# A change to a kernel

A Trainium2 kernel in raw Bass. Each change is traced through the code before it is run; then its result is given, and at the end why.

## The inputs

From the reference program:

~~~python
D_MODEL = 1024
BATCH = 1
SEQ = 256
DEPTH = 2
CHUNK = 64
N_MEM = 256
N_BRANCH = 5
BRANCH_WIDTH = D_MODEL // 2
N_HEADS = 4
HEAD_DIM = BRANCH_WIDTH // N_HEADS
SB_BLOCK = 128
GMLP_BLOCK = 128
GM_GROUPS = 4
CONV_WIDTH = 4
ROPE_BASE = 10000.0
EPS = 1e-6
_first_inputs = first_inputs
_narrow_inputs = first_inputs
XA_HEADS = 4
XA_HD = D_MODEL // XA_HEADS
W_A = D_MODEL
H_A = 8
HD_A = W_A // H_A
CONV_A = 4
C_RG = 8.0
W_B = D_MODEL // 2
POOL_WINDOWS = (2, 4, 8, 16)
G_B = len(POOL_WINDOWS)
HD_B = W_B // G_B
IN_AB = 2 * W_A + W_B
OUT_AB = W_A + W_B
CONV_C = 31
D_FF = 3 * D_MODEL
CONV_F = 3
N_EVEN = (DEPTH + 1) // 2
N_ODD = DEPTH // 2
_drawn_inputs = setup_inputs
def setup_inputs(seed=0):
    out = dict(first_inputs(seed))
    for name, value in second_inputs(seed + 1).items():
        if name != "x":
            out[name + "_2"] = value
    return out
def setup_inputs(seed=0):
    import zlib
    import numpy as np
    out = dict(_drawn_inputs(seed))
    spreads = {}
    factors = {'ab_norm_2': 6.898,
     'a_conv_b_2': 4.79,
     'a_gate_x_b_2': 8.0,
     'a_gate_a_b_2': 8.0,
     'b_group_b_2': 8.0,
     'c_norm_2': 25.709,
     'c_b_pw1_2': 47.451,
     'c_dw_b_2': 36.162,
     'c_ln_g_2': 33.012,
     'c_ln_b_2': 64.0,
     'c_b_pw2_2': 52.904,
     'xa_norm_2': 8.0,
     'xa_mem_norm_2': 8.0,
     'f_norm_2': 4.029,
     'f_dw_b_2': 8.0,
     'final_norm_2': 7.738}
    for name, (base, spread) in spreads.items():
        noise = np.random.default_rng([zlib.crc32(name.encode()), seed]).standard_normal(out[name].shape)
        drawn = base * np.exp(spread * noise) if base else spread * noise
        out[name] = jnp.asarray(drawn.astype(out[name].dtype))
    for name, factor in factors.items():
        out[name] = (out[name] * factor).astype(out[name].dtype)
    return out
~~~

## The kernel

This version passes the check below. Parts that the changes do not touch are left out, as marked.

~~~python
import concourse.bass as bass
import numpy as np
from concourse import mybir
from contextlib import ExitStack
F32 = mybir.dt.float32
F32R = mybir.dt.float32r
I32 = mybir.dt.int32
ACT = mybir.ActivationFunctionType
ALU = mybir.AluOpType
AX = mybir.AxisListType
P = 128
S, D = 256, 1024
NT, KD = S // P, D // P
DEPTH = 2
W = D // 2
# ... lines 16 to 18 left out
RAW = 8
# ... lines 20 to 32 left out
C_ID, C_TRI, C_LKM, C_NB, C_MLN, C_GMM = 0, 128, 256, 640, 1024, 1152
C_DEC, C_INV, C_ONE = 1280, 2304, 2368
# ... lines 35 to 40 left out
    for at, inner, valid, other in ((C_LKM, -1.0, 0.0, -1.0), (C_NB, 0.0, -BIG, 0.0)):
# ... lines 42 to 48 left out
        at = C_DEC + 2 * P * h
# ... lines 50 to 57 left out
class Count:
    def __init__(self, known, now):
        self.known, self.marks, self.n, self.now = known, {}, 0, now
        self.split = 0
        self.unit = 0
# ... lines 63 to 67 left out
    def __call__(self, *names):
        self.n += 1
        for name in names:
# ... lines 71 to 73 left out
            self.marks["unit", self.stage, name] = self.unit
        return 1
    def at(self, name, stage=None):
        return self.known[stage or self.stage, name] if self.known else 1
    def split_at(self, name, stage=None):
        return self.known["split", stage or self.stage, name] if self.known else 0
    def unit_at(self, name, stage=None):
        return self.known["unit", stage or self.stage, name] if self.known else 0
    def has(self, name, stage):
        return self.known is not None and (stage, name) in self.known
def build(nc, A, out, known):
    kn = known or [None] * 4
    now = [None]
    PC, SC, VC, GC = (Count(kn[i], now) for i in range(4))
    ctx = ExitStack()
    with ctx:
        def sb(name, shape, dt=F32):
            return ctx.enter_context(nc.sbuf_tensor(name, shape, dt))
        def sem(name):
            return ctx.enter_context(nc.semaphore(name))
# ... lines 94 to 98 left out
        with nc.sbuf_tensor("weights_lo", [P, RAW, 1024], F32R) as low_of_raw:
            w_lo = low_of_raw
        raw = sb("weights_raw", [P, RAW, 1024])
# ... lines 102 to 104 left out
        arena = sb("arena", [P, 24, 1024])
# ... lines 106 to 108 left out
        wsT = sb("spatial_weights", [P, 4, P])
# ... lines 110 to 122 left out
        epsc = st[:, 10, 0:1]
        mem_rstd = [st[:, 11, t:t + 1] for t in range(NT)]
        ps = [ctx.enter_context(nc.psum_tensor(f"bank{i}", [P, 512], F32)) for i in range(BANKS)]
        pe_done, act_done, vec_done, pool_done = (sem(n) for n in ("pe_done", "act_done", "vec_done", "pool_done"))
        raw_full = [sem(f"raw{i}_full") for i in range(RAW)]
        hi_done, lo_done = sem("hi_done"), sem("lo_done")
        ident_in, const_in, x0_in, x1_in, mem_in = (sem(n) for n in ("ident_in", "const_in", "x0_in", "x1_in", "mem_in"))
# ... lines 130 to 135 stand in the diff
            return arena[:, i:i + n, :].rearrange("p a n -> p (a n)")
        def tok(i):
            return arena[:, i, :].rearrange("p (t n) -> p t n", t=NT)
        def tok4(i):
            return arena[:, i, :].rearrange("p (t h n) -> p t h n", t=NT, h=H)
        def feat(i, n=1):
            return sec(i, n).rearrange("p (j s) -> p j s", s=S)
# ... lines 143 to 146 left out
        def con(at, n=P):
# ... lines 148 to 152 left out
        ident, ones = con(C_ID), con(C_ONE)
        junk = wsT[:, :, :].rearrange("p g q -> p (g q)")
# ... lines 155 to 165 left out
        def four(*names):
            return [(n, i) for n in names for i in range(4)]
        def pick(name, *at):
            return [(name, i) for i in at]
        CONV_PE = (4, 5, 6, 7)
        CONV_DVE, CONV_POOL = ((0, 1), (2,)), 3
# ... lines 172 to 184 stand in the diff
        ORDER = {}
        for l in range(DEPTH):
            ORDER[f"L{l}"] = (four("mk") + (two("mv") if l == 0 else []) + four("hT") + four("sbq") + four("sbk") + pick("mlif", 0)
                              + two("sbv") + two("sbz") + pick("mrs", 0) + (two("mv") if l else []) + four("sbs") + four("mlq") + four("mlk") + four("sbw") + two("mlv")
                              + pick("mle", 0) + four("mld") + two("sby", "mlo", "mlz") + four("mls") + two("rtq", "rtk") + four("mly")
                              + two("rtv", "rtz", "gmu", "gmv", "rqT", "rkT", "gmz") + four("rts")
                              + four("xaq") + two("rty", "xaz", "gmy") + four("xas") + GATES(0) + four("xap")
                              + GATES(1) + two("xay") + GATES(2) + GATES(3) + two("yT4") + four("gate4", "up4") + pick("mgT", 0, 1) + pick("o", 0, 1) + pick("mgT", 2, 3) + pick("o", 2, 3))
            ORDER[f"X{l}"] = (pick("v", 2, 3) + four("hT", "q") + pick("q", 4, 5) + pick("s", 0, 1) + pick("q", 6, 7) + pick("p", 0, 1) + pick("s", 2, 3) + pick("oT", 0, 1)
                              + pick("p", 2, 3) + pick("o", 0, 1) + pick("oT", 2, 3) + pick("o", 2, 3))
            ORDER[f"F{l}"] = ((pick("k", 0, 1) if l == 0 else []) + four("hT") + (pick("k", 2, 3) if l == 0 else []) + four("o")
                              + [g for j in range(6) for g in four(f"g{j}", f"u{j}")])
# ... lines 197 to 203 stand in the diff
        last, touched, held = {}, [0] * BANKS, set()
        for stage in ("L0", "L1", "AB", "X0", "F0", "C", "X1", "F1"):
            for name, i in ORDER[stage]:
                if name in HELD:
                    b = PLACE[stage, HELD[name], i]
                    held.discard(b)
                else:
# ... lines 211 to 215 left out
                    if name in HELD.values() or (stage[0] == "X" and name == "v") or (stage, name) == ("C", "y"):
                        held.add(b)
                    if (stage, name, i) == ("C", "v", 0):
# ... lines 219 to 226 left out
        def ahead(C, i):
            if C.stage == "L0":
                return (2, 2, 3, 3)[i]
            return 2 + {"L1": 1, "AB": 1, "X0": 1, "X1": 1, "F0": 2, "C": 2}.get(C.stage, 0)
        def bank(C, name, i=0):
            return ps[PLACE[C.stage, name, i]]
# ... lines 233 to 236 left out
        def weight_order():
            got = []
            def kmaj(name, lead):
                ap = A[name]
# ... lines 241 to 256 left out
            def plain(ap):
                got.append((False, ap))
# ... lines 259 to 264 left out
            for l in range(DEPTH):
# ... lines 266 to 268 left out
                else:
                    got.extend((True, A["first_units"][:, n]) for n in range(4))
# ... lines 271 to 286 left out
            def heads(name):
                return A[name][0].rearrange("h i j -> i h j")
# ... lines 289 to 293 left out
            plain(heads("b_group_w_2"))
            plain(heads("a_gate_a_w_2"))
            plain(heads("a_gate_x_w_2"))
# ... lines 297 to 302 left out
            for l in range(DEPTH):
# ... lines 304 to 310 left out
                    if j < 6:
                        for c in (j * W, (6 + j) * W):
                            halved("f_w_up_2", (l,), c)
                    if j:
                        chunk("f_w_down_2", (l,), j - 1)
                if l == 0:
                    halved("xa_wk_2", (1,), W)
# ... lines 318 to 325 stand in the diff
                    col("xa_wv_2", (1,), W, (0, 1, 2))
            return got
        UNITS = weight_order()
        SPLITS = [n for n, (s, _) in enumerate(UNITS) if s]
        NTH = {n: q for q, n in enumerate(SPLITS)}
        def width(n):
            src = UNITS[n][1]
# ... lines 333 to 335 left out
        def gate_columns(n):
            return raw[:, n % RAW, 0:KD * 2 * H].rearrange("p (k c m) -> p k c m", k=KD, c=2)
        def splitter(C, emit):
            def up_to(n):
                while C.split < min(n, len(SPLITS)):
                    emit(C.split, SPLITS[C.split])
                    C.split += 1
            def for_tile(name, i, stage=None):
                n, u = PC.split_at((name, i), stage), PC.unit_at((name, i), stage)
                while 0 < n < len(SPLITS) and SPLITS[n] < u + RAW - 2 and (n < SPLIT or SPLITS[n - SPLIT] < u - 1):
                    n += 1
                up_to(n)
            def past(name, i, more, stage=None):
                if known:
                    up_to(PC.split_at((name, i), stage) + more)
# ... lines 351 to 353 left out
        def _(sp):
            def mem_piece(i):
                k0, k1 = MEM_PIECES[i]
                a, b = (C_MEM + k0 * S if i else 0), C_MEM + k1 * S
                sp.dma_start(first_rows[:, a:b], A["memT"][:, a:b]).then_inc(memT_in[i], 16)
            mem_piece(0)
            for n, (split, src) in enumerate(UNITS):
                r = n % RAW
                if n == 0:
                    dst = raw[:, 0, 0:W].rearrange("p (k m) -> p k m", k=2)
                    sp.dma_start(dst, src[:, 0:2, :]).then_inc(first_in, 16)
                    mem_piece(1)
                    dst = raw[:, 0, W:2 * W].rearrange("p (k m) -> p k m", k=2)
                    sp.dma_start(dst, src[:, 2:4, :]).then_inc(raw_full[0], 16)
                    continue
                if n == 1:
                    sp.wait_ge(memT_in[0], 16)
                if n == 2:
                    sp.wait_ge(first_in, 16)
                    mem_piece(2)
                    sp.wait_ge(raw_full[0], 16)
                if n == 3:
                    sp.wait_ge(raw_full[1], 16)
                if n == 4:
                    sp.wait_ge(memT_in[2], 16)
                if n == 6:
                    for t, s in enumerate((x0_in, x1_in)):
                        sp.dma_start(xs[:, t, :], A["x"][0][t * P:(t + 1) * P, :]).then_inc(s, 16)
                    sp.dma_start(cst[:, 0:P], A["constants"][:, 0:P]).then_inc(ident_in, 16)
                if n == 5:
# ... lines 384 to 389 stand in the diff
                dst = raw[:, r, 0:k * m].rearrange("p (k m) -> p k m", k=k)
                if m < 64:
                    with nc.allow_non_contiguous_dma(reason="eight gate columns"):
                        sp.dma_start(dst, src).then_inc(raw_full[r], 16)
                else:
                    sp.dma_start(dst, src).then_inc(raw_full[r], 16)
            sp.wait_ge(vec_done, VC.at("final0", "end"))
            sp.dma_start(out[0][0:P, :], rows_of(0)[:, 0, :]).then_inc(out_done, 16)
            sp.wait_ge(act_done, SC.at("half", "end"))
            sp.dma_start(out[0][P:S, 0:W], rows_of(0)[:, 1, 0:W]).then_inc(out_done, 16)
            sp.wait_ge(vec_done, VC.at("final1", "end"))
            sp.dma_start(out[0][P:S, W:D], rows_of(0)[:, 1, W:D]).then_inc(out_done, 16)
            sp.wait_ge(out_done, 48)
        @block.gpsimd
        def _(pool):
            GC.enter("L0")
            nc.gpsimd.memset(epsc, EPS).then_inc(pool_done, GC("eps"))
            with nc.allow_non_contiguous_dma(reason="one position per partition"):
                pool.dma_start(pos_i[:, :], A["positions"][0].rearrange("(t p) -> p t", p=P)).then_inc(pos_in, 16)
            for n, name in enumerate(("b_igate", "b_fgate")):
                for l in range(DEPTH):
                    with nc.allow_non_contiguous_dma(reason="one bias per partition"):
                        pool.dma_start(bif[32 * n:32 * n + H, l:l + 1], A[name][l].rearrange("(h a) -> h a", a=1)).then_inc(bif_in, 16)
            def layer_rows(l):
                for name, o, n in (("norm_post", 0, D), ("gm_ln_g", D, W), ("gm_ln_b", D + W, W)):
                    pool.dma_start(brow[:, o:o + n], A[name][l].rearrange("(a n) -> a n", a=1).to_broadcast([P, n]))\
                        .then_inc(brow_in, 16)
            for l in range(DEPTH):
                GC.enter(f"L{l}")
                if l == 0:
                    pool.wait_ge(pe_done, PC.at(("mv", 1)))
                    pool.dma_start(arena[:, 6:8, :], A["mem"][0].rearrange("(t p) d -> p t d", p=P)).then_inc(mem_in, 16)
                if l:
                    pool.wait_ge(pe_done, PC.at(("up4", 3), "L0"))
                    pool.dma_start(arena[:, 17:19, :], A["mem_2"][0].rearrange("(t p) d -> p t d", p=P)).then_inc(mem2_in, 16)
                    pool.wait_ge(act_done, SC.at("n_hi7", "L0"))
                    pool.wait_ge(vec_done, VC.at("n_lo3", "L0"))
                    pool.dma_start(first_rows[:, C_MEM:], A["mem_2T"]).then_inc(mem2T_in, 16)
                    pool.wait_ge(vec_done, VC.at("res", "L0"))
                    layer_rows(1)
                pool.wait_ge(pe_done, PC.at(("hT", 3)))
                nc.gpsimd.memset(stab.bitcast(F32), 0.0).then_inc(pool_done, GC("stab0"))
                if l == 0:
                    pool.dma_start(cols2[:, :], A["columns_2"]).then_inc(cols2_in, 16)
                    pool.wait_ge(pe_done, PC.at(("sbv", 1)))
# ... lines 435 to 437 left out
                pool.dma_start(wsT[:, :, :], A["gm_wsT"][l]).then_inc(ws_in, 16)
                nc.gpsimd.tensor_tensor(sec(10), sec(10), sec(9), ALU.mult).then_inc(pool_done, GC("mloz"))
            pool.wait_ge(pe_done, PC.at(("up4", 3), "L1"))
            pool.dma_start(sec(17), A["windows"]).then_inc(win_in, 16)
            pool.wait_ge(vec_done, VC.at("res", "L1"))
            pool.dma_start(brow[:, 0:D], A["c_b_pw2_2"].to_broadcast([P, D])).then_inc(brow_in, 16)
            pool.dma_start(brow[:, D:2 * D], A["final_norm_2"].rearrange("(a d) -> a d", a=1).to_broadcast([P, D]))\
                .then_inc(brow_in, 16)
# ... lines 446 to 476 stand in the diff
                    .then_inc(pool_done, GC(f"added{n}", *([f"dw{ft}"] if d == 30 else [])))
                pool.wait_ge(pool_done, GC.n)
            pool.wait_ge(brow_in, 8 * 16)
            pool.wait_ge(vec_done, VC.at("xn11"))
            for t in range(NT):
                nc.gpsimd.tensor_tensor(xs[:, t, :], xs[:, t, :], brow[:, 0:D], ALU.add).then_inc(pool_done, GC(f"bias{t}"))
        @block.scalar
        def _(act):
            def link(ins, *names):
                ins.then_inc(act_done, SC(*names))
                act.wait_ge(act_done, SC.n)
            def emit(q, n):
                if n == 0:
                    act.wait_ge(first_in, 16)
                    nc.scalar.activation(w_hi[:, 0, 0:W], raw[:, 0, 0:W], ACT.Copy).then_inc(first_hi, 1)
                    act.wait_ge(raw_full[0], 16)
                    nc.scalar.activation(w_hi[:, 0, W:2 * W], raw[:, 0, W:2 * W], ACT.Copy).then_inc(hi_done, 1)
                    return
                act.wait_ge(raw_full[n % RAW], 16 * (n // RAW + 1))
                if q >= SPLIT:
                    act.wait_ge(pe_done, PC.at(SPLITS[q - SPLIT], "unit"))
                w = width(n)
                if w < W:
                    nc.scalar.activation(spread(w_hi[:, q % SPLIT, :], 0), gate_columns(n), ACT.Copy).then_inc(hi_done, 1)
                    return
                nc.scalar.activation(w_hi[:, q % SPLIT, 0:w], raw[:, n % RAW, 0:w], ACT.Copy).then_inc(hi_done, 1)
            up_to, for_tile, past = splitter(SC, emit)
            def filled(name, i=0, more=None):
                if more is None:
                    for_tile(name, i)
                else:
                    past(name, i, more)
                act.wait_ge(pe_done, PC.at((name, i)))
                return bank(SC, name, i)
# ... lines 511 to 513 left out
            def copy(dst, name, i, func=ACT.Copy, *marks, view=None, **kw):
                b = filled(name, i)
                link(nc.scalar.activation(dst, (view(b) if view else b[:, :]), func, **kw), ("free", name, i), *marks)
            def claim(name, i):
                stage, *tile = BEFORE[SC.stage, name, i]
                key = ("free", *tile)
                if VC.has(key, stage):
                    act.wait_ge(vec_done, VC.at(key, stage))
                return bank(SC, name, i)
            def part(dst, name, i, *marks):
                link(nc.scalar.activation(dst, halves(filled(name, i)), ACT.Copy), *marks)
# ... lines 525 to 558 left out
            def gains(col, c):
                for i in range(4):
                    b = halves(filled("hT", i, ahead(SC, i)))
                    for j in range(2):
                        k = 2 * i + j
                        link(nc.scalar.activation(h_hi[:, k, :], b[:, j, :], ACT.Copy, scale=c[:, col + k:col + k + 1]),
                             f"h_hi{k}")
            def mem_gains(dst, col, c, of):
                act.wait_ge(vec_done, after_vec("memn", of))
                for k in range(KD):
                    link(nc.scalar.activation(dst[0][:, k, :], memT[:, k, :], ACT.Copy, scale=c[:, col + k:col + k + 1]),
# ... lines 570 to 574 left out
            def layer(l):
                SC.enter(f"L{l}")
                if l == 0:
# ... lines 578 to 581 left out
                    for k in range(2, KD):
# ... lines 583 to 586 left out
                        link(nc.scalar.activation(hi[:, k, :], memT[:, k, :], ACT.Copy, scale=cols[:, 8 + k:9 + k]), f"m_hi{k}")
                    up_to(5)
                    act.wait_ge(pool_done, GC.at("eps"))
# ... lines 590 to 596 left out
                    for t in range(NT):
                        b = filled("mv", t, 2)
                        link(nc.scalar.activation(tok(5)[:, t, :], b[:, :], ACT.Copy), ("free", "mv", t), f"mv{t}")
# ... lines 600 to 604 left out
                for f in range(4):
                    b = filled("sbq", f)
                    link(nc.scalar.activation(feat(0)[:, f, :], b[:, 0:S], ACT.Copy, scale=HD ** -0.5), f"sbq.part{f}")
# ... lines 608 to 615 left out
                if l == 0:
                    for t in range(NT):
                        link(nc.scalar.activation(tok(5)[:, t, :], tok(5)[:, t, :], ACT.Copy, scale=mem_rstd[t]), f"mvs{t}")
                for t in range(NT):
                    copy(tok(2)[:, t, :], "sbv", t, ACT.Copy, f"sbv{t}")
# ... lines 621 to 683 left out
                def head_norm(name):
                    log_exp_table()
                    act.wait_ge(vec_done, after_vec(name + ".cen"))
                    act.wait_ge(pool_done, GC.at("mloz"))
# ... lines 688 to 716 left out
                def gates(b):
# ... lines 718 to 722 left out
                    elif b == 0:
                        act.wait_ge(pool_done, GC.at("mloz"))
# ... lines 725 to 745 left out
                for i in range(4):
                    n, t = divmod(i, 2)
# ... lines 748 to 765 left out
            for name, s, c in (("ga", 16, COL_AB + 56), ("gx", 8, COL_AB + 48)):
                for i in range(4):
                    b = halves(filled(name, i))
                    for j in range(2):
                        ft = 2 * i + j
                        link(nc.scalar.activation(feat(s, 2)[:, ft, :], b[:, j, :], ACT.Sigmoid, bias=cols2[:, c + ft:c + ft + 1]),
                             *([("free", name, i), f"{name}{i}"] if j else []))
# ... lines 773 to 786 left out
            for i in range(2):
                copy(v[:, i, 0:512], "v", i, ACT.Copy)
            for n in range(2):
                act.wait_ge(vec_done, after_vec(f"ya{n}"))
                link(nc.scalar.activation(h_hi[:, 4 * n:4 * n + 4, :], feat(10 + n), ACT.Copy), f"ya{n}hi")
            def cross(l):
                SC.enter(f"X{l}")
                v = rows_of(20 if l == 0 else 14)
                next_norm("AB" if l == 0 else "C")
# ... lines 796 to 798 left out
                def soft(h):
                    act.wait_ge(vec_done, after_vec(f"max{h}"))
                    b = filled("s", h)
                    for t in range(NT):
                        link(nc.scalar.activation(pr[:, h * 512 + t * S:h * 512 + (t + 1) * S], b[:, t * S:(t + 1) * S], ACT.Exp,
                                                  scale=1.0 / 16, bias=st[:, 4, 2 * h + t:2 * h + t + 1],
                                                  accum_out=st[:, 5, 2 * h + t:2 * h + t + 1]),
                             *([("free", "s", h), f"e{h}"] if t else []))
# ... lines 807 to 809 left out
                for h in range(2):
                    copy(sec(8, 2)[:, h * 512:(h + 1) * 512], "p", h, ACT.Copy, f"pT{h}")
                soft(2)
                soft(3)
                for i in range(2, 4):
                    copy(v[:, i - 2, 512:1024], "v", i, ACT.Copy)
                for h in range(2):
                    part(h_hi[:, 2 * h:2 * h + 2, :], "oT", h, f"oT{h}hi")
                for h in range(2, 4):
                    copy(sec(8, 2)[:, h * 512:(h + 1) * 512], "p", h, ACT.Copy, f"pT{h}")
# ... lines 820 to 823 left out
            def ffn(l):
# ... lines 825 to 830 left out
                def high(j):
                    act.wait_ge(vec_done, after_vec(f"h{j}"))
                    link(nc.scalar.activation(F_HL[j % 2][0], feat(j % 2), ACT.Copy), f"h{j}hi")
# ... lines 834 to 849 left out
            SC.enter("C")
# ... lines 851 to 854 left out
            def products(first, end):
                for n in range(first, end):
                    ft, d = TAPS[n]
                    if n >= RING:
                        act.wait_ge(pool_done, GC.at(f"added{n - RING}"))
                    c = w0 + 8 * (30 - d) + ft
                    nc.scalar.activation(product(n), feat(2, 2)[:, ft, 0:S - d], ACT.Identity, scale=cols2[:, c:c + 1])\
                        .then_inc(act_done, SC(f"product{n}"))
            for q in range(4):
                b = halves(filled("cb", q))
                for j in range(2):
                    ft = 2 * q + j
                    c = COL_C + 16 + ft
                    link(nc.scalar.activation(feat(0, 2)[:, ft, :], b[:, j, :], ACT.Sigmoid, bias=cols2[:, c:c + 1]),
                         *([("free", "cb", q), f"cb{q}"] if j else []))
                for_tile("ca", q)
                if q == 2:
                    products(4, 14)
                for ft in ((0, 1), (2, 3), (), ())[q]:
                    act.wait_ge(vec_done, after_vec(f"glu{ft}"))
                    out = feat(16, 2)[:, ft, :]
                    for i, pair in enumerate(CONV_DVE):
                        if ft in pair:
                            out = halves(claim("y", i))[:, pair.index(ft), :]
                    link(nc.scalar.activation(out, feat(2, 2)[:, ft, :], ACT.Identity, scale=cols2[:, w0 + 240 + ft:w0 + 241 + ft],
                                              bias=cols2[:, COL_C + 24 + ft:COL_C + 25 + ft]), f"tap{ft}")
# ... lines 881 to 890 stand in the diff
                        y = feat(16, 2)[32 * g:32 * g + 32, ft, :].rearrange("p (n j) -> p j n", j=4)[:, j, :]
                        nc.scalar.activation(y, b[32 * j:32 * j + 32, 64 * g:64 * g + 64], ACT.Identity,
                                             bias=cols2[32 * j:32 * j + 32, c:c + 1])\
                            .then_inc(act_done, SC(*([("free", "cv", ft), f"cv{ft}"] if (g, j) == (3, 3) else [])))
            log_exp_table()
            for u in range(4):
                act.wait_ge(vec_done, after_vec(f"cen{u}"))
# ... lines 898 to 907 left out
            for i in range(2):
                copy(v[:, i, 0:512], "v", i, ACT.Copy)
            cross(1)
            ffn(1)
            SC.enter("end")
            next_norm("F1")
            act.wait_ge(vec_done, after_vec("gained", "F1"))
            link(nc.scalar.activation(rows_of(0)[:, 1, 0:W], rows_of(0)[:, 1, 0:W], ACT.Copy, scale=st[:, 1, 1:2]), "half")
            up_to(len(SPLITS))
        @block.vector
        def _(dve):
            def link(ins, *names):
                ins.then_inc(vec_done, VC(*names))
                dve.wait_ge(vec_done, VC.n)
            tt, ts, stt = nc.vector.tensor_tensor, nc.vector.tensor_scalar, nc.vector.scalar_tensor_tensor
            def emit(q, n):
# ... lines 924 to 931 left out
                tt(w_lo[:, n % RAW, 0:w], raw[:, n % RAW, 0:w], w_hi[:, q % SPLIT, 0:w].bitcast(F32), ALU.subtract)\
                    .then_inc(lo_done, 1)
            up_to, for_tile, past = splitter(VC, emit)
            def filled(name, i=0, more=None):
                if more is None:
                    for_tile(name, i)
                else:
                    past(name, i, more)
                dve.wait_ge(pe_done, PC.at((name, i)))
                return bank(VC, name, i)
# ... lines 942 to 948 left out
            def normalise(src, dst, name, mark):
                for t in range(NT):
                    dve.wait_ge(act_done, after_act(f"{name}.rstd{t}"))
                    if t and mark == "xn":
                        for n in range(2):
                            at = slice(n * 512, (n + 1) * 512)
                            link(ts(dst[:, t, at], src[:, t, at], st[:, 1, t:t + 1], None, ALU.mult), f"xn1{n}")
                    else:
                        link(ts(dst[:, t, :], src[:, t, :], st[:, 1, t:t + 1], None, ALU.mult), f"{mark}{t}")
            def whole_norm(src, dst, name, mark, based=False):
# ... lines 959 to 961 left out
                normalise(src, dst, name, mark)
            def low_part(col, c):
                for i in range(4):
                    b = halves(filled("hT", i, ahead(VC, i)))
                    for j in range(2):
                        k = 2 * i + j
                        dve.wait_ge(act_done, after_act(f"h_hi{k | 1}"))
                        link(stt(h_lo[:, k, :], b[:, j, :], c[:, col + k:col + k + 1], h_hi[:, k, :].bitcast(F32),
                                 ALU.mult, ALU.subtract), *([("free", "hT", i), "h_lo%d" % i] if j else []))
            def both(dst, name, f, more=None):
                b = filled(name, f, more)[:, :].rearrange("p (n s) -> p s n", n=2)
                link(nc.vector.tensor_reduce(dst, b, AX.X, ALU.add), ("free", name, f), f"{name}sum{f}")
            def all_of(dst, name, at, more=None):
                for f in at:
                    both(dst[:, f, :], name, f, more)
            def mem_low(dst, col, c):
                for k in range(KD):
                    dve.wait_ge(act_done, after_act(f"n_hi{k}"))
                    link(stt(dst[1][:, k, :], memT[:, k, :], c[:, col + k:col + k + 1], dst[0][:, k, :].bitcast(F32),
                             ALU.mult, ALU.subtract), *([f"n_lo{k // 2}"] if k % 2 else []))
            def low_of_bank(name, i, hi, lo, waits, *marks):
                b = halves(filled(name, i, 4 if name == "mgT" and i < 2 else None))
                dve.wait_ge(act_done, act_mark(waits) if name == "mgT" and i < 2 else after_act(waits))
                link(tt(lo, b, hi.bitcast(F32), ALU.subtract), ("free", name, i), *marks)
# ... lines 986 to 1012 left out
            def residual(then):
                for n, t in pieces("X"):
                    if n and not t:
                        for i in range(NT):
                            base("h", i, then)
                        if then == "end":
# ... lines 1019 to 1021 left out
                    link(tt(xv, b[:, :], xv, ALU.add), ("free", "o", 2 * n + t), f"res{n}{t}")
            def layer(l):
# ... lines 1024 to 1065 left out
                dve.wait_ge(pool_done, GC.at("stab0"))
# ... lines 1067 to 1159 left out
                dve.wait_ge(pool_done, GC.at("mloz"))
# ... lines 1161 to 1185 left out
                    link(nc.vector.tensor_copy(tok(22)[:, t, :], b[:, :]), ("free", "rty", t))
# ... lines 1187 to 1276 left out
            for d in range(4):
                w = 2 ** d
                dst = feat(13 + d % 2)
# ... lines 1280 to 1393 left out
            def glu(i):
                b = halves(filled("ca", i))
                dve.wait_ge(act_done, after_act(f"cb{i}"))
# ... lines 1397 to 1402 left out
            def taps(i, between):
                acc = halves(bank(VC, "y", i))
                dve.wait_ge(act_done, after_act(f"tap{CONV_DVE[i][-1]}"))
                for d in range(1, 31):
                    between(d)
                    for j, ft in enumerate(CONV_DVE[i]):
                        c = w0 + 8 * (30 - d) + ft
                        dst = y[:, ft, d:S] if d == 30 else acc[:, j, d:S]
# ... lines 1411 to 1414 left out
                    link(nc.vector.tensor_copy(y[:, ft, 0:30], acc[:, j, 0:30]), f"dw{ft}", *([("free", "y", i)] if j == len(CONV_DVE[i]) - 1 else []))
# ... lines 1416 to 1431 left out
            dve.wait_ge(act_done, after_act(f"cv{CONV_PE[-1]}"))
            dve.wait_ge(pool_done, GC.at(f"dw{CONV_POOL}"))
# ... lines 1434 to 1447 left out
            dve.wait_ge(pool_done, GC.at("bias1"))
# ... lines 1449 to 1457 left out
        def _(pe):
            mm = nc.tensor.matmul
            at = [0]
            ALL = (0, 1, 2, 3)
            def begin(name, i=0):
                before = BEFORE[PC.stage, name, i]
                if before is not None:
                    stage, *tile = before
                    key = ("free", *tile)
                    if SC.has(key, stage):
                        pe.wait_ge(act_done, SC.at(key, stage))
                    elif VC.has(key, stage):
                        pe.wait_ge(vec_done, VC.at(key, stage))
                    else:
                        assert known is None, before
                return bank(PC, name, i)
            def end(ins, name, i=0):
                ins.then_inc(pe_done, PC((name, i)))
            def unit(k, m, high=False):
                n = at[0]
                at[0] += 1
                PC.unit = at[0]
                assert width(n) == k * m
                shape = "p (k m) -> p k m"
                if n not in NTH:
                    pe.wait_ge(raw_full[n % RAW], 16 * (n // RAW + 1))
                    return raw[:, n % RAW, 0:k * m].rearrange(shape, k=k)
                q = NTH[n]
                PC.split += 1
                if high:
                    if n:
                        pe.wait_ge(hi_done, q + 1)
                else:
                    pe.wait_ge(lo_done, q + 1)
                return [x[:, i, 0:k * m].rearrange(shape, k=k) for x, i in ((w_hi, q % SPLIT), (w_lo, n % RAW))]
            def low_half():
                pe.wait_ge(lo_done, PC.split)
# ... lines 1495 to 1498 left out
            def used(ins, *names):
                ins.then_inc(pe_done, PC(*names))
                PC.marks["unit", at[0] - 1] = PC.n
# ... lines 1502 to 1649 left out
            def layer(l):
# ... lines 1651 to 1706 left out
                for h in range(H):
# ... lines 1708 to 1712 left out
                    end(mm(diagonals, ident_r[:, :], mask_r.unsqueeze(1).to_broadcast([P, 2, P]), start=False, stop=True,
                           skip_group_check=True), "mld", h)
# ... lines 1715 to 1755 left out
                pe.wait_ge(vec_done, VC.at("wsT"))
# ... lines 1757 to 1830 left out
            for i in range(2):
                b = halves(begin("pl", i))
                for j in range(2):
                    ins = mm(b[:, j, :], w[:, 2 * i + j, :], feat(16)[:, 2 * i + j, :], start=True, stop=True)
                if i == 0:
                    end(ins, "pl", i)
            used(ins, ("pl", 1))
            for name in ("ga", "gx"):
                w = unit(8, P)
                for i in range(4):
                    pe.wait_ge(vec_done, VC.at(f"xr{i}"))
                    b = halves(begin(name, i))
                    for j in range(2):
                        ins = mm(b[:, j, :], w[:, 2 * i + j, :], feat(2, 2)[:, 2 * i + j, :], start=True, stop=True)
                    if i < 3:
                        end(ins, name, i)
                used(ins, (name, 3))
# ... lines 1848 to 1858 left out
            def cross(l):
                PC.enter(f"X{l}")
# ... lines 1861 to 1865 left out
                def logits(h):
                    b = halves(begin("s", h))
                    for t in range(NT):
                        for d in range(2):
                            ins = mm(b[:, t, :], q[:, 2 * h + d, t * P:(t + 1) * P], k[:, 2 * h + d, :], start=d == 0, stop=d == 1)
                    end(ins, "s", h)
                def p_T(h):
                    pe.wait_ge(vec_done, VC.at(f"pn{h}"))
                    b = halves(begin("p", h))
                    for m in range(2):
                        for t in range(NT):
                            o = h * 512 + t * S + m * P
                            ins = nc.tensor.transpose(b[:, m, t * P:(t + 1) * P], sec(2, 2)[:, o:o + P], ident)
                    end(ins, "p", h)
                def values(h):
                    pe.wait_ge(act_done, SC.at(f"pT{h}"))
                    b = halves(begin("oT", h))
                    for d in range(2):
                        for m in range(2):
                            c = h * 256 + d * P
                            ins = mm(b[:, d, :], v[:, m, c:c + P], sec(8, 2)[:, h * 512 + m * S:h * 512 + (m + 1) * S],
                                     start=m == 0, stop=m == 1)
                    end(ins, "oT", h)
# ... lines 1889 to 1911 left out
            def ffn(l):
                PC.enter(f"F{l}")
# ... lines 1914 to 1931 left out
            PC.enter("C")
# ... lines 1933 to 1935 left out
            def proj_Q(name, q, staged=False):
                b = halves(begin(name, q))
                def tile(u, kk, j, n, wp, sp_):
                    return mm(b[:, j, :], wp[:, kk, j * P:(j + 1) * P], sp_[:, 4 * u + kk, :],
                              start=u == 0 and kk == 0 and n == 0 and j == 0, stop=u == 1 and kk == 3 and n == 2,
                              skip_group_check=True)
                for u in range(2):
                    w = unit(4, S, high=staged)
# ... lines 1944 to 1959 left out
                    used(ins, *([(name, q)] if u else []))
            mean = []
            def mu(*tiles):
                for k in tiles:
                    if not mean:
                        mean.append(begin("mu", 0))
                    if k == CONV_POOL:
                        pe.wait_ge(pool_done, GC.at(f"dw{k}"))
                    elif k in CONV_PE:
                        pe.wait_ge(act_done, SC.at(f"cv{k}"))
                    else:
                        pe.wait_ge(vec_done, VC.at(f"dw{k}"))
                    ins = mm(mean[0][:, 0:S], ones, feat(16, 2)[:, k, :], start=k == 0, stop=k == CONV_PE[-1])
                    if k == CONV_PE[-1]:
                        end(ins, "mu", 0)
# ... lines 1975 to 2004 stand in the diff
                pe.wait_ge(act_done, SC.at(f"sq{k // 2}"))
                ins = mm(b[:, 0:S], ones, feat(10, 2)[:, k, :], start=k == 0, stop=k == KD - 1)
            end(ins, "var", 0)
            proj_T("v", 0, src=M_HL["X"], us=(2, 3), first=False)
            for n in range(2):
                proj_T("o", 2 * n, **({} if n else dict(hi=(vec_done, lambda k: VC.at(f"c_hi{k // 2}")), lo=lambda u: VC.at(f"c_lo{u}"))))
            cross(1)
            ffn(1)
            assert at[0] == len(UNITS)
    return [C.marks for C in (PC, SC, VC, GC)]
# ... lines 2015 to 2020 left out
_LAID = ["conv_phases", "memT", "first_units", "mem_2T", "columns_2", "gm_wsT", "constants", "windows"]
# ... lines 2022 to 2027 left out
def conv_phases(np, w):
# ... lines 2029 to 2031 left out
    for lag in range(9):
        for i in range(4):
            for j in range(4):
                d = 4 * lag + j - i
                if 0 <= d <= 30:
                    got[i, c, :, :, lag, j, c] = np.transpose(taps[30 - d], (2, 0, 1))
    return got.reshape(P, 4 * 4 * 9 * P)
def laid_out(np, inputs):
    I = inputs
# ... lines 2041 to 2049 left out
    got = {"conv_phases": conv_phases(np, I["c_dw_w_2"][0]), "memT": np.concatenate([columns(np, first + [np.zeros((C_MEM - 52 * DEPTH, P), np.float32)]), feature_major(np, I["mem"][0])], 1), "mem_2T": feature_major(np, I["mem_2"][0]),
# ... lines 2051 to 2053 left out
def kernel(**inputs):
# ... lines 2055 to 2060 left out
    known, before = None, ()
    while known != before:
        before = known
        nc = _bacc.Bacc("TRN2", target_bir_lowering=False, num_devices=1, dynamic_dma_scratch_size=4096)
        A = {n: nc.dram_tensor(f"in_{n}_dram", arrays[f"in_{n}_dram"].shape,
# ... lines 2066 to 2068 left out
        known = build(nc, A, out, known)
    r = _run(nc, [arrays], core_ids=[0])
    return r.results[0]["out_0_dram"]
~~~

## The check

Each version is built for the chip and then run in the instruction-level simulator with its race detector on. The run must end, and the outputs must be finite and agree with the reference within bounds. A version can fail by a data race, a semaphore race, a deadlock, NaN or inf, wrong values, a read of memory that it has not written, or a refusal by the build. The simulator fills memory that was never written with NaN and refuses most reads of bytes that still belong to an earlier tile.

## Change 1, to the kernel above

~~~diff
--- before.py
+++ after.py
@@ -130,6 +130,7 @@
         pos_in, bif_in, cols2_in, mem2_in = (sem(n) for n in ("pos_in", "bif_in", "cols2_in", "mem2_in"))
         brow_in, win_in, ws_in, out_done = (sem(n) for n in ("brow_in", "win_in", "ws_in", "out_done"))
         phase_in = [sem(f"phase{i}_in") for i in range(2)]
+        later_in = [[sem(f"phase{i}_{g}_in") for g in range(4)] for i in (2, 3)]
         memT_in = [sem(f"memT{i}_in") for i in range(3)]
         mem2T_in, first_in, first_hi = (sem(n) for n in ("mem2T_in", "first_in", "first_hi"))
         def sec(i, n=1):
@@ -172,13 +173,15 @@
         TAPS = [(CONV_POOL, d) for d in range(1, 31)]
         RING = 6
         LAGS, HALO = 9, 8
-        RESIDENT = {4: (sec(18, 4), sec(14)[:, 0:512]), 5: (sec(8, 4), sec(14)[:, 512:1024])}
+        AREA = {4: (sec(18, 4), sec(14)[:, 0:512]), 5: (sec(8, 4), sec(14)[:, 512:1024])}
         def phases(ft):
             at = {4: 0, 5: 288, 6: 576}.get(ft)
             t = sec(23)[:, 512:800] if at is None else sec(15)[:, at:at + 288]
             return t.rearrange("p (g n) -> p g n", g=4)
-        def resident(ft, n):
-            return RESIDENT[ft][n // 32][:, n % 32 * P:(n % 32 + 1) * P]
+        def moved(g, i):
+            return wsT[:, g, 96 - 32 * i:P]
+        def phase_matrix(ft, n):
+            return AREA[4 + ft % 2][n // 32][:, n % 32 * P:(n % 32 + 1) * P]
         def product(n):
             return feat(22, 2)[:, n % RING, TAPS[n][1]:S]
         GATES = lambda b: two(f"yT{b}") + four(f"gate{b}", f"up{b}")
@@ -197,7 +200,7 @@
         ORDER["AB"] = (four("k", "hT", "pu", "rec") + pick("k", 4, 5, 6, 7) + two("pl")
                        + four("ga", "gx", "gate") + pick("v", 0, 1) + four("o"))
         ORDER["C"] = (pick("k", 4, 5) + four("hT") + pick("k", 6, 7) + pick("cb", 0) + pick("ca", 0) + pick("y", 0) + pick("cb", 1) + pick("ca", 1)
-                      + pick("cb", 2) + pick("ca", 2) + pick("y", 1) + pick("cb", 3) + pick("ca", 3) + pick("cv", *CONV_PE)
+                      + pick("cb", 2) + pick("ca", 2) + pick("y", 1) + pick("cb", 3) + pick("ca", 3) + pick("dl", 4, 5) + pick("cv", 4) + pick("dl", 6, 7) + pick("cv", 5, 6, 7)
                       + pick("mu", 0) + pick("v", 0, 1) + pick("var", 0) + four("o"))
         HELD = {"sbw": "sbs"}
         PLACE, BEFORE = {}, {}
@@ -318,8 +321,6 @@
                     for q in range(4):
                         quarter("c_w_pw1_2", (0,), D + q * S)
                         quarter("c_w_pw1_2", (0,), q * S)
-                    for n in range(9):
-                        plain(A["conv_phases"][:, 9216 + 1024 * n:9216 + 1024 * (n + 1)].rearrange("p (k m) -> p k m", k=8))
                     col("xa_wv_2", (1,), 0)
                     for c in (0, 1):
                         col("c_w_pw2_2", (0,), c * W)
@@ -384,6 +385,17 @@
                     sp.wait_ge(raw_full[2], 16)
                 if n == 11:
                     sp.dma_start(cst[:, P:C_ALL], A["constants"][:, P:C_ALL]).then_inc(const_in, 16)
+                if n == PC.unit_at(("ca", 3), "C") + RAW:
+                    for i in range(2):
+                        for g in range(4):
+                            sp.wait_ge(pe_done, PC.at(("group", 4 + i, g), "C"))
+                            o = 4608 * (2 + i) + 9 * P * g
+                            if g < 3:
+                                sp.dma_start(AREA[4 + i][0][:, 9 * P * g:9 * P * (g + 1)], A["conv_phases"][:, o:o + 9 * P])\
+                                    .then_inc(later_in[i][g], 16)
+                                continue
+                            sp.dma_start(AREA[4 + i][0][:, 27 * P:32 * P], A["conv_phases"][:, o:o + 5 * P]).then_inc(later_in[i][g], 16)
+                            sp.dma_start(AREA[4 + i][1], A["conv_phases"][:, o + 5 * P:o + 9 * P]).then_inc(later_in[i][g], 16)
                 if n >= RAW:
                     sp.wait_ge(pe_done, PC.at(n - RAW, "unit"))
                 k, m = src.shape[1], src.shape[2]
@@ -446,31 +458,24 @@
             GC.enter("C")
             pool.wait_ge(pe_done, PC.at(("oT", 3), "X0"))
             def phase_weights(n, ft):
-                for dst, a, b in zip(RESIDENT[ft], (0, 4096), (4096, 4608)):
+                for dst, a, b in zip(AREA[ft], (0, 4096), (4096, 4608)):
                     pool.dma_start(dst, A["conv_phases"][:, 4608 * n + a:4608 * n + b]).then_inc(phase_in[n], 16)
-            def deal(ft):
-                pool.wait_ge(vec_done, VC.at(f"glu{ft}"))
-                for g in range(4):
-                    for i in range(4):
-                        src = feat(2, 2)[32 * g:32 * g + 32, ft, :].rearrange("p (n i) -> p i n", i=4)[:, i, :]
-                        nc.gpsimd.tensor_copy(phases(ft)[32 * i:32 * i + 32, g, HALO:HALO + 64], src)\
-                            .then_inc(pool_done, GC(*([f"dealt{ft}"] if (g, i) == (3, 3) else [])))
-                        pool.wait_ge(pool_done, GC.n)
             phase_weights(0, 4)
             pool.wait_ge(pe_done, PC.at(("o", 3), "F0"))
             phase_weights(1, 5)
             pool.wait_ge(pe_done, PC.at(("hT", 3)))
             for ft in CONV_PE:
                 nc.gpsimd.memset(phases(ft)[:, :, 0:HALO], 0.0).then_inc(pool_done, GC())
+            nc.gpsimd.memset(wsT[:, :, :], 0.0).then_inc(pool_done, GC())
+            pool.wait_ge(pool_done, GC.n)
+            for g in range(4):
+                q = slice(32 * g, 32 * g + 32)
+                nc.gpsimd.tensor_copy(wsT[q, g, 96:P], ident[q, q])\
+                    .then_inc(pool_done, GC(*(["moves"] if g == 3 else [])))
+                pool.wait_ge(pool_done, GC.n)
             for n, (ft, d) in enumerate(TAPS):
                 if n == 0:
                     pool.wait_ge(act_done, SC.at(f"tap{CONV_POOL}"))
-                if n == 12:
-                    deal(4)
-                    deal(5)
-                if n == 18:
-                    deal(6)
-                    deal(7)
                 pool.wait_ge(act_done, SC.at(f"product{n}"))
                 y = feat(16, 2)[:, ft, d:S]
                 nc.gpsimd.tensor_tensor(y, y, product(n), ALU.add)\
@@ -881,10 +886,21 @@
                 if q in (1, 2):
                     products(*((0, 4) if q == 1 else (14, 18)))
             past("ca", 3, SPLIT)
-            products(18, 30)
+            def dealt(ft):
+                act.wait_ge(pe_done, PC.at(("dl", ft)))
+                b = bank(SC, "dl", ft)
+                link(nc.scalar.activation(phases(ft)[:, :, HALO:HALO + 64], b[:, 0:S].rearrange("p (g n) -> p g n", g=4), ACT.Copy),
+                     ("free", "dl", ft), f"dealt{ft}")
+            dealt(4)
+            dealt(5)
+            products(18, 22)
+            dealt(6)
+            dealt(7)
+            products(22, 30)
             v = rows_of(14)
             for n, ft in enumerate(CONV_PE):
-                b = filled("cv", ft)
+                act.wait_ge(pe_done, PC.at(("cv", ft)))
+                b = bank(SC, "cv", ft)
                 for g in range(4):
                     for j in range(4):
                         c = COL_PH + 4 * n + g
@@ -1975,30 +1991,36 @@
             for q in range(4):
                 proj_Q("cb", q, staged=q == 0)
                 proj_Q("ca", q)
-            w = None
+            pe.wait_ge(pool_done, GC.at("moves"))
+            def deal(ft):
+                pe.wait_ge(vec_done, VC.at(f"glu{ft}"))
+                b = begin("dl", ft)
+                x = feat(2, 2)[:, ft, :].rearrange("p (n i) -> p i n", i=4)
+                for g in range(4):
+                    for i in (3, 2, 1, 0):
+                        ins = mm(b[0:32 * i + 32, 64 * g:64 * g + 64], moved(g, i), x[:, i, :], start=i == 3, stop=i == 0,
+                                 skip_group_check=True)
+                end(ins, "dl", ft)
+            deal(4)
+            deal(5)
             for n, ft in enumerate(CONV_PE):
-                pe.wait_ge(pool_done, GC.at(f"dealt{ft}"))
-                if ft in RESIDENT:
+                if ft == 5:
+                    deal(6)
+                    deal(7)
+                if ft == 7:
+                    mu(0, 1, 4)
+                pe.wait_ge(act_done, SC.at(f"dealt{ft}"))
+                if n < 2:
                     pe.wait_ge(phase_in[n], 32)
                 b = begin("cv", ft)
-                for m in range(4 * LAGS):
-                    g, lag = divmod(m, LAGS)
-                    if ft in RESIDENT:
-                        mat = resident(ft, m)
-                    else:
-                        o = (4 * LAGS * (n - 2) + m) % 8
-                        if o == 0:
-                            w = unit(8, P)
-                        mat = w[:, o, :]
-                    ins = mm(b[:, 64 * g:64 * g + 64], mat, phases(ft)[:, g, HALO - lag:HALO - lag + 64], start=lag == 0,
-                             stop=lag == LAGS - 1)
-                    if ft not in RESIDENT and o == 7 and m < 4 * LAGS - 1:
-                        used(ins)
-                if ft in RESIDENT or o != 7:
-                    end(ins, "cv", ft)
-                else:
-                    used(ins, ("cv", ft))
-            mu(0, 1, 2, 3, 4, 5, 6, 7)
+                for g in range(4):
+                    if n >= 2:
+                        pe.wait_ge(later_in[n - 2][g], 16 if g < 3 else 32)
+                    for lag in range(LAGS):
+                        ins = mm(b[:, 64 * g:64 * g + 64], phase_matrix(ft, LAGS * g + lag), phases(ft)[:, g, HALO - lag:HALO - lag + 64],
+                                 start=lag == 0, stop=lag == LAGS - 1)
+                    ins.then_inc(pe_done, PC(*([("group", ft, g)] if n < 2 else []), *([("cv", ft)] if g == 3 else [])))
+            mu(5, 2, 3, 6, 7)
             proj_T("v", 0, src=M_HL["X"], us=(0, 1), last=False)
             b = begin("var", 0)
             for k in range(KD):
~~~

### Trace

1. Hunks in order.
- `later_in`: 2×4 new semaphores, `phase2_0_in` to `phase3_3_in`.
- `RESIDENT` becomes `AREA`; new `moved(g, i)` on `wsT`, and `phase_matrix`.
- `ORDER["C"]`: PSUM tiles `dl` 4 to 7 around `cv`.
- `weight_order`: nine plain conv units removed.
- SP: at `n == PC.unit_at(("ca", 3), "C") + RAW`, ten DMAs into AREA 4 and 5.
- Pool: `deal` removed; `wsT` zeroed and four 32×32 identities copied in, mark `moves`.
- ACT: `dealt(ft)` copies `dl` banks to `phases`; `cv` loses its `for_tile`.
- PE: deals by matmul, `cv` from AREA, `mu` split in two calls.

2. Is the deal arithmetically right? `wsT[32g+r, g, 96+r] = 1`, all else 0. `moved(g, i)` is columns 96-32i to 127, so 32, 64, 96 or 128 wide. Column 96+r becomes output partition 32i+r. Hence `out[32i+r, 64g+n] = x[32g+r, i, n]` = feat at 4n+i, exactly the removed copy `phases[32i.., g, HALO+n]`. Widths agree: `b[0:32*i+32]`. For i=3 the shape is 128×64, for i=0 it is 32×64.

3. Written bits. For g=0, i=3 has start and writes all four quadrants. Then i=2 adds to partitions 0-95, i=1 to 0-63, i=0 to 0-31; the added values are zeros except in its own quadrant. The next g starts in the same bank and clears bits of columns 0-63, but not data, as the Trainium skill's PSUM page states, and those columns are finished. Does the stop on only 32 partitions matter? `last_mm` has no effect on the chip by that page, and `skip_group_check=True` is given. Sound.

4. Who fills `wsT` first? Pool memsets all of it, `pool.wait_ge(pool_done, GC.n)`, then copies with a wait after each. Source and target partitions are the same 32. `pe.wait_ge(pool_done, GC.at("moves"))` precedes `deal(4)`; the halo memsets were counted earlier and waited too, so the columns 0:8 read by `cv` are covered. Pool reads `ident` after `("hT", 3)` on PE, which transposes with it.

5. `junk` is the same memory as `wsT`. Could a norm write it during stage C? Its uses are in left-out lines. Stage C's opening norm precedes `hT`, on which Pool waits; the following norm needs `o` results, and PE issues those after `dl` 7. Nothing printed puts a use between.

6. `phases` bytes. ft 4, 5, 6 are in section 15 at 0, 288, 576 (end 864); ft 7 is in section 23 at 512:800. The product ring uses 6×256 = 1536 elements, that is section 22 and 23[0:512]; disjoint. `dealt` writes 4×64 from `b[:, 0:S]`, into columns 8:72 of each 72. PE waits `dealt{ft}` on `act_done`, and `link` increments it on the activation itself. The lost Pool wait on `glu{ft}` is replaced by `pe.wait_ge(vec_done, VC.at(f"glu{ft}"))`, which guards the new reader of `feat(2, 2)`.

7. DMA ranges. g=0: o=9216 (i=0), 1152 columns into AREA[4][0][0:1152]. g=2: into 2304:3456. g=3: 27P:32P is 640 columns from o, then 512 columns from o+640 to o+1152 into AREA[4][1]. For i=1, g=3 the end is 4608·3+3456+1152 = 18432, the full width. `phase_matrix(6, 35)` reads AREA[4][1] at 3P:4P, and ft 7 picks AREA[5]. Correct.

8. Overwrite and arrival. Group g's matrices 9g to 9g+8 are replaced after `("group", 4+i, g)`, incremented by the last lag's matmul; matmuls complete in order. Readers wait 16 for g<3 and 32 for g=3, each on its own semaphore with one or two DMAs, full totals only. No partial count is used.

9. Does anything else write AREA late, now that it lives until `cv` 7? `sq` goes to `feat(10, 2)`, sections 10 and 11, after `cen`, which needs `mu`, which stops on tile 7 after `cv` 7. `v` goes to sections 14 and 15 [0:512] after `("v", i)` on PE, also later. Other vector writers are left out.

10. Weight stream. Let U be the unit count after `ca` 3. The removed nine units carried 72 matrices = 2·36, and PE no longer calls `unit` in `cv`, so `assert at[0] == len(UNITS)` balances. SP has loaded up to U+7 (needing unit U-1, the last of `ca` 3) before it stops for groups. Unit U+8 would need unit U anyway, consumed after `cv`. No `used` mark is missing. In the first build `known` is None, so n=8 matches and `at` gives 1; harmless.

11. Can the split emission hang? ACT's `past("ca", 3, SPLIT)` asks for SPLIT more split units, U to U+SPLIT-1, each freed by an already consumed split. SPLIT's value is left out; it must be at most 8. Raw, low weights and arena alone take 160 KiB, so with the other tensors w_hi at 4 KiB a slot cannot have more than about ten, and `RAW - 2` with `SPLITS[n - SPLIT] < u - 1` reads as a smaller ring. DVE's `for_tile` at `mu` reaches Q+RAW-2, the same as before, while `v` 0's first half takes two.

12. Cycles. PE: dl4, dl5, cv4, dl6, dl7, cv5, cv6, mu part, cv7. ACT: dealt 4, 5, products 18-21, dealt 6, 7, products 22-29, cv 4. Products wait on Pool adds, which wait on earlier products only. dl6 stands behind cv4, which needs dealt4, issued before. SP's group-4 waits come before group-5 ones, and cv6 needs only the former. No loop.

13. `mu` begins before `cv` 7 although ordered after it. With y0 and y1 held, six banks remain if BANKS is 8: cv4 to cv7 take four different ones counting dl between, and `mu` follows cv4's bank in least-recent order. Its `free` key comes from ACT's cv4 evacuation, independent of cv7. The mean starts on k=0 and stops on k=7; order 0,1,4,5,2,3,6,7 covers all eight. Each k has its wait.

14. Weighing. No failure was found. The riskiest access is the AREA refill under `cv`, closed by `sp.wait_ge(pe_done, PC.at(("group", 4 + i, g), "C"))` and by the `later_in` waits. Residual risk lies in unseen `junk` uses, SPLIT and bank placement. The forecast is a pass.

Verdict before the run: it passes the check (chance of passing: 82 in 100).

### Result

The version passed the check. It also gave the right result on a Trainium2 chip.

## Why change 1 passed

A near version failed with a data race:

~~~text
RaceCondition: Single-core race (core 0)
WRITE(arena) without proper synchronization with prior op WRITE(arena) which is Pool instruction #39, but this WRITE is only synchronized with Pool instructions through #27.
Prior Instruction I-1265 :  PL Memset out=[dt.float32@arena_set+22784:[[24576, 128], [1, 608]]] mode=Const constant=0  update:S[pool_done]++1
Current Instruction I-4259 : ACT Activation out=[dt.float32@arena_set+22786:[[24576, 128], [1, 254]]] in=[dt.float32@arena_set+2816:[[24576, 128], [1, 254]], 0, dt.float32@vector_columns_2_set+355:[[632, 128], [1, 1]], 0] func=ActivationFunctionType.Identity  update:S[act_done]++1
~~~

From that version to this one (the hunks that bear on the fault; 8 others are left out):

~~~diff
--- before.py
+++ after.py
@@ -179,8 +180,7 @@
             return t.rearrange("p (g n) -> p g n", g=4)
         def moved(g, i):
-            o = 256 + 128 * g + 96 - 32 * i
-            return sec(22)[:, o:o + P]
-        def resident(ft, n):
-            return RESIDENT[ft][n // 32][:, n % 32 * P:(n % 32 + 1) * P]
+            return wsT[:, g, 96 - 32 * i:P]
+        def phase_matrix(ft, n):
+            return AREA[4 + ft % 2][n // 32][:, n % 32 * P:(n % 32 + 1) * P]
         def product(n):
             return feat(22, 2)[:, n % RING, TAPS[n][1]:S]
@@ -458,10 +467,11 @@
             for ft in CONV_PE:
                 nc.gpsimd.memset(phases(ft)[:, :, 0:HALO], 0.0).then_inc(pool_done, GC())
-            nc.gpsimd.memset(sec(22)[:, 256:864], 0.0).then_inc(pool_done, GC())
+            nc.gpsimd.memset(wsT[:, :, :], 0.0).then_inc(pool_done, GC())
             pool.wait_ge(pool_done, GC.n)
             for g in range(4):
                 q = slice(32 * g, 32 * g + 32)
-                nc.gpsimd.tensor_copy(sec(22)[q, 352 + 128 * g:384 + 128 * g], ident[q, q])\
+                nc.gpsimd.tensor_copy(wsT[q, g, 96:P], ident[q, q])\
                     .then_inc(pool_done, GC(*(["moves"] if g == 3 else [])))
+                pool.wait_ge(pool_done, GC.n)
             for n, (ft, d) in enumerate(TAPS):
                 if n == 0:
~~~

The weak place is where the move matrices live while ACT fills the product ring. `product(n)` uses six 256-element slots from section 22. For n = 1 the tap is 2, so ACT writes from 22528 + 256 + 2 = 22786, 254 elements, exactly as the message shows. The near version's Pool memset `sec(22)[:, 256:864]` begins at 22784 and covers slots 1 and 2 and part of slot 3. For n < RING `products` performs no wait on Pool, and the message reports ACT synchronised only through Pool #27, while the memset is #39. A wait alone would hardly have sufficed: products 1 to 3 are issued before the deals, over matrices that PE still needs (likely wrong values, not run).

Here `moved` returns `wsT[:, g, 96 - 32 * i:P]`, and memset and copies go to `wsT`, outside the arena. Each later step is ordered: Pool waits `GC.n` after the memset and after every copy, and PE waits `GC.at("moves")`. The ring ends at section 23, column 512, where the ft 7 phases begin.

The deciding rule, from the code and the message: a Pool write and an ACT write to the same bytes need a semaphore between them.

The refill of `AREA` is closed separately by the `group` waits and by full totals of 16 or 32 on `later_in`.

The trace in hindsight. The forecast was right. Steps 4 and 6 carry it: PE waits for `moves`, and the ring is disjoint from the phases. The trace never sets the matrices' new home against the ring, which was the near version's fault.

Step 11 is false: "Raw, low weights and arena alone take 160 KiB". `weights_lo` leaves its `with` before `raw` is allocated, so the two very likely share bytes: 32 + 96 = 128 KiB. Its bound of "about ten" slots falls with that.

Step 5 (uses of `junk`), step 9 (other vector writers), step 11 (SPLIT) and step 13 (BANKS and placement) rest on left-out lines or a guess. The pass settles that none of them breaks in the simulator, and the chip run gave the right result.

To carry over. When constant matrices are placed in a buffer shared with a rotating ring, compute the element range of every ring slot and check both who orders the first ring writes after the initialisation and whether the matrices are still read later.
